# A change to a kernel

A Trainium2 kernel in Tile. Each change is traced through the code before it is run; then its result is given, and at the end why.

## The inputs

From the reference program:

~~~python
D_MODEL = 1024
BATCH = 1
SEQ = 256
DEPTH = 1
LRU_WIDTH = 512
LRU_BLOCKS = 8
LRU_BLOCK_DIM = LRU_WIDTH // LRU_BLOCKS
LRU_C = 8.0
CONV_WIDTH = 4
GDN_HEADS = 4
GDN_DK = 128
GDN_DV = 128
GDN_CHUNK = 64
SB_HEADS = 8
SB_DH = 64
SB_BLOCK = 128
GLA_HEADS = 4
GLA_DK = 128
GLA_DV = 128
GLA_GATE_RANK = 16
GLA_TAU = 16.0
GLA_CHUNK = 16
N_BRANCHES = 4
BRANCH_WIDTH = 512
N_EXPERTS = 16
N_GROUPS = 4
EXPERTS_PER_GROUP = N_EXPERTS // N_GROUPS
TOP_K = 2
D_EXPERT = 512
LN_EPS = 1e-5
NORM_EPS = 1e-6
DN_ALPHA = (2 * DEPTH) ** 0.25
DN_BETA = (8 * DEPTH) ** -0.25
IN_SPLITS = (
    LRU_WIDTH,
    3 * GDN_HEADS * GDN_DK,
    GDN_HEADS,
    GDN_HEADS,
    GDN_HEADS * GDN_DV,
    3 * SB_HEADS * SB_DH,
    GLA_HEADS * (2 * GLA_DK + GLA_DV),
    GLA_GATE_RANK,
    GLA_HEADS * GLA_DV,
    N_BRANCHES * D_MODEL,
)
D_IN = sum(IN_SPLITS)
_first_inputs = first_inputs
_narrow_inputs = first_inputs
DEPTH_2 = 2
N_MIXERS = 2
N_LAYERS_A = (DEPTH_2 + 1) // 2
def setup_inputs(seed=0):
    out = dict(first_inputs(seed))
    for name, value in second_inputs(seed + 1).items():
        if name != "x":
            out[name + "_2"] = value
    return out
def setup_inputs(seed=0):
    import zlib
    import numpy as np
    out = dict(_drawn_inputs(seed))
    spreads = {}
    factors = {'ada_b_2': 6.74,
     'pre_norm_2': 7.525,
     'post_norm_2': 8.0,
     'diff_lambda_2': 8.0,
     'diff_subln_2': 8.0}
    for name, (base, spread) in spreads.items():
        noise = np.random.default_rng([zlib.crc32(name.encode()), seed]).standard_normal(out[name].shape)
        drawn = base * np.exp(spread * noise) if base else spread * noise
        out[name] = __import__('jax').numpy.asarray(drawn.astype(out[name].dtype))
    for name, factor in factors.items():
        out[name] = (out[name] * factor).astype(out[name].dtype)
    return out
~~~

## The kernel

This version passes the check below. Parts that the changes do not touch are left out, as marked.

~~~python
import math
from contextlib import ExitStack, contextmanager
import numpy as np
import concourse.bass as bass
import concourse.bacc as bacc
import concourse.tile as tile
from concourse import mybir
from concourse.bass_utils import run_bass_kernel_spmd
from concourse.masks import make_identity
F32 = mybir.dt.float32
F32R = mybir.dt.float32r
BF16 = mybir.dt.bfloat16
I32 = mybir.dt.int32
AF = mybir.ActivationFunctionType
OP = mybir.AluOpType
PSUM = bass.MemoryType.PSUM
DRAM = bass.MemoryType.DRAM
P = 128
T = 256
D = 1024
KC = D // P
# ... lines 22 to 25 left out
def behind(tc, chain):
    with ExitStack() as c:
        for i in chain:
            c.enter_context(tc.issue_after(i))
        yield
SHIFT = {"whi": (0, 0x20, 0x08), "wlo": (0x38, 0x10, 0x30)}
class Weights:
    def __init__(self, tc, pool, n_raw=3, n_split=3, ahead=1):
        self.tc, self.nc, self.pool = tc, tc.nc, pool
        self.after = []
        self.splitting = True
        self.bufs = {"raw": n_raw, "whi": n_split, "wlo": n_split, "wex": 0, "rex": 0, "b4": 0, "wey": 0, "wez": 0, "wea": 0, "x": 0}
# ... lines 38 to 41 left out
        self.raw = {}
        self.split = {}
        self.next_dma = self.next_split = self.pos = self.low = 0
# ... lines 45 to 47 left out
        self.held = None
# ... lines 49 to 53 left out
        self.bufs[tag] = n
# ... lines 55 to 66 left out
    def _free(self, tag):
# ... lines 68 to 73 left out
        return j < (self.pos - 1 if self.slabs[j][0] == "ada" else self.low)
# ... lines 75 to 87 left out
    def _dma(self, j):
        kind, parts, a, b = self.slabs[j][:4]
        tag = self._raw_tag(j)
        if tag == "b4":
# ... lines 92 to 94 left out
            self.raw[j] = two = [self.pools[tag].tile([P, h, b], F32, name=tag, tag=tag, bufs=8) for _ in range(2)]
# ... lines 96 to 101 left out
        self.raw[j] = t
        tv = t[:, :a * b].rearrange("p (a b) -> p a b", a=a)
        with behind(self.tc, self.tenth if tag == "wez" else []):
            for sl, src in parts:
                p0, rows = sl[4] if len(sl) > 4 else 0, src.shape[0]
                ins = self.nc.sync.dma_start(out=tv[p0:p0 + rows, sl[0]:sl[1], sl[2]:sl[3]], in_=src).ins
        if j == 10:
            self.tenth = [ins]
# ... lines 110 to 112 left out
    def _split_ops(self, i):
# ... lines 114 to 120 left out
        for c0 in range(0, n, SPL):
            c1 = min(n, c0 + SPL)
            nc.scalar.activation(hi[:, c0:c1], t[:, c0:c1], AF.Copy)
            nc.vector.tensor_tensor(lo[:, c0:c1], t[:, c0:c1], hi[:, c0:c1].bitcast(F32), op=OP.subtract)
# ... lines 125 to 143 left out
    def next(self):
        while self.slabs[self.pos][0] == "ada":
            self.side(self.slabs[self.pos][4], self._take())
        return self._take()
    def side_some(self, n):
        while n and self.pos < len(self.slabs) and self.slabs[self.pos][0] == "ada":
            self.side(self.slabs[self.pos][4], self._take())
            n -= 1
    def group(self, n):
        self.held = self.pos
        r = [self.next() for _ in range(n)]
        self.held = None
        return r
    def retire(self, tag):
        assert self.hist[tag][-1][0] < self.pos
        self.bufs[tag] = 0
        return lambda shape, dt, name: self.pools[tag].tile(shape, dt, name=name, tag=tag, bufs=1)
    def hold(self):
        self.held = self.pos
    def release(self, last=False):
# ... lines 164 to 166 left out
        self.held = i + 1
        self.low = max(self.low, self.held)
# ... lines 169 to 171 left out
    def _take(self):
        i = self.pos
        self.pos += 1
        kind, parts, a, b = self.slabs[i][:4]
        self.n_used += kind == "split"
        self.low = max(self.low, i if self.held is None else self.held)
# ... lines 178 to 285 left out
def scaled(k, t, x, ss, xn):
    nc = k.nc
    r = rms(k, ss)
    k.chain = [nc.scalar.activation(xn[:, :512], x[:, t, :512], AF.Copy, scale=r).ins,
               nc.vector.tensor_scalar(xn[:, 512:], x[:, t, 512:], r, None, op0=OP.mult).ins]
    return xn
def xpose(k, t, xn, a, b, xT):
# ... lines 293 to 306 left out
    return [s.ins, v.ins]
def xsplit(k, t, xT):
    ts = slice(t * P, (t + 1) * P)
    for h in range(2):
        hs = slice(4 * h, 4 * h + 4)
        k.nc.scalar.activation(xT.h[:, hs, ts], xT.f[:, hs, ts], AF.Copy)
        k.nc.vector.tensor_tensor(xT.l[:, hs, ts], xT.f[:, hs, ts], xT.h[:, hs, ts].bitcast(F32), op=OP.subtract)
def xpose_plain(k, t, xn, xTh, xTl):
    nc = k.nc
    ts = slice(t * P, (t + 1) * P)
    for h in range(2):
# ... lines 318 to 322 left out
        c = [nc.scalar.activation(xTh[:, hs, ts], ps, AF.Copy).ins,
             nc.vector.tensor_tensor(xTl[:, hs, ts], ps, xTh[:, hs, ts].bitcast(F32), op=OP.subtract).ins]
    return c
def ln_params(nc, a, nm, t):
    for i, s in enumerate("gb"):
        src = a[f"{nm}_{s}"][0]
# ... lines 329 to 344 left out
def mixer_consts(k, cp, tp):
# ... lines 346 to 367 left out
    low = tp.tile([P, P], F32, name="low", tag="mc_low", bufs=1)
    nc.gpsimd.memset(low, 1.0)
    nc.gpsimd.affine_select(out=low, in_=low, pattern=[[-1, P]], compare_op=OP.is_gt, fill=0.0,
                            base=0, channel_multiplier=1)
    for l in range(6):
        nc.vector.scalar_tensor_tensor(k.lev[:, l], xf, float(2 << l), low, op0=OP.is_ge, op1=OP.mult)
    nc.vector.tensor_tensor(k.lev[:, 0:5], k.lev[:, 0:5], k.lev[:, 1:6], op=OP.subtract)
    k.lev0n = tp.tile([P, P], F32, name="lev0n")
    nc.gpsimd.memset(low, -1.0)
    nc.gpsimd.affine_select(out=low, in_=low, pattern=[[1, P]], compare_op=OP.is_gt, fill=0.0,
                            base=0, channel_multiplier=-1)
    nc.vector.scalar_tensor_tensor(k.lev0n, xf, 1.0, low, op0=OP.is_equal, op1=OP.mult)
# ... lines 380 to 389 left out
def mixer_slabs(w_in, w_branch, w_out):
# ... lines 391 to 397 left out
    (_, src), = parts
# ... lines 399 to 418 left out
class Mixer:
    def __init__(self, k, ctx, a, x, xTh, xTl):
# ... lines 421 to 425 left out
        self.pp = e(tc.tile_pool(name="mpers", bufs=1))
        self.tp = e(tc.tile_pool(name="mtmp", bufs=2))
# ... lines 428 to 451 left out
    def pst(self, tag, shape, bufs=2):
# ... lines 453 to 478 left out
    def conv(self, out, ps, w, nch, bias=None):
        nc = self.k.nc
        for c in range(nch):
            if bias is None:
                nc.scalar.activation(out[:, c], ps[:, c], AF.Copy, scale=w(3, c))
# ... lines 484 to 489 left out
        k, nc, pp, tp = self.k, self.k.nc, self.pp, self.tp
# ... lines 491 to 566 left out
    def gdn_in(self, later, then):
# ... lines 568 to 592 left out
        for _ in self.bg:
            pass
    def gdn_pre(self):
        k, nc, pp, tp = self.k, self.k.nc, self.pp, self.tp
# ... lines 597 to 603 left out
        nc.vector.tensor_tensor(ed, pg[:, 8:12], gcc[:, 0], op=OP.subtract)
# ... lines 605 to 609 left out
        for c in range(2):
# ... lines 611 to 613 left out
            for h in range(4):
                nc.vector.scalar_tensor_tensor(dt[:, c, h], gb[:, h], gcc[:, c, h:h + 1], k.neg, op0=OP.subtract, op1=OP.add)
# ... lines 616 to 621 left out
        for c in range(2):
            cs = slice(c * P, (c + 1) * P)
            bb = self.pst("gdn", [P, 4, P])
            for h in range(4):
                nc.tensor.transpose(bb[:, h], self.beta[:, c, h:h + 1].to_broadcast([P, P]), k.ident)
            da = self.b2([P, 4, P], "da")
            nc.vector.tensor_tensor(da, dt[:, c], bb, op=OP.mult)
# ... lines 629 to 640 left out
            nc.scalar.activation(TN[c], pt, AF.Copy)
        self.gs = dt, qd, ed, nbe, AT, TT, TN
    def gdn(self):
        k, nc, pp, tp = self.k, self.k.nc, self.pp, self.tp
        dt, qd, ed, nbe, AT, TT, TN = self.gs
        for l in range(1, 7):
            for c in range(2):
# ... lines 648 to 656 left out
                nc.vector.tensor_tensor(TT[c], TT[c], p3, op=OP.subtract)
                yield
                if l < 6:
# ... lines 660 to 662 left out
                    nc.scalar.activation(TN[c], p2, AF.Copy)
# ... lines 664 to 667 left out
        at = {}
# ... lines 669 to 706 left out
        nc.scalar.activation(oT[:, :, 0:P], po, AF.Copy)
# ... lines 708 to 711 left out
        R = self.b2([P, 4, P], "R")
# ... lines 713 to 724 left out
        nc.scalar.activation(oT[:, :, P:T], po, AF.Copy)
        self.g_o = oT
    def out_norm(self, oT, wcol, gate, yh, yl):
        k, nc, tp = self.k, self.k.nc, self.tp
        for h in range(0, 4, 2):
# ... lines 730 to 743 left out
            nc.scalar.activation(yh[:, hs], y, AF.Copy)
            nc.vector.tensor_tensor(yl[:, hs], y, yh[:, hs].bitcast(F32), op=OP.subtract)
# ... lines 746 to 751 left out
    def gla_in(self):
        nc, pp, tp = self.k.nc, self.pp, self.tp
# ... lines 754 to 756 left out
        for t, sc in ((self.lk, 1.0), (self.lq, 128 ** -0.5)):
            for s in range(2):
                ps = self.fm2()
                nc.scalar.activation(t[:, 2 * s:2 * s + 2], ps, AF.Copy, scale=sc)
# ... lines 761 to 763 left out
    def gla_gates(self):
        k, nc, pp, tp = self.k, self.k.nc, self.pp, self.tp
        bc = self.c4("l_bc")
        for hh in range(2):
# ... lines 768 to 778 left out
            nc.vector.scalar_tensor_tensor(u, u, 0.0, e, op0=OP.min, op1=OP.subtract)
# ... lines 780 to 789 left out
        nc.vector.tensor_tensor(el, lst, mid, op=OP.subtract)
# ... lines 791 to 795 left out
        nc.vector.tensor_tensor(d3, b3, mid.to_broadcast([P, 32, 32]), op=OP.subtract)
# ... lines 797 to 807 left out
    def gla(self):
        k, nc, pp, tp = self.k, self.k.nc, self.pp, self.tp
        at = self.k.b4.tile([P, 2, 4, P], F32, name="l_at", tag="b4", bufs=N4)
# ... lines 811 to 817 left out
        for c in range(2):
# ... lines 819 to 827 left out
            nc.scalar.activation(kd[:, c], pk, AF.Copy)
# ... lines 829 to 832 left out
        for c in range(2):
# ... lines 834 to 855 left out
            nc.scalar.activation(oT[:, :, c * P:(c + 1) * P], po, AF.Copy)
        self.l_o = oT
    def sb_qk(self, i):
# ... lines 859 to 862 left out
        self.k.nc.scalar.activation(t[:, 2 * s:2 * s + 2], self.fm2(), AF.Copy, scale=sc)
# ... lines 864 to 868 left out
    def sb_exp(self):
# ... lines 870 to 872 left out
        for q in range(4):
# ... lines 874 to 884 left out
            self.last = nc.scalar.activation(e, e, AF.Exp, scale=-1.0).ins
            self.zs.append(zs)
            self.sp.append(e)
    def sb(self, yh, yl):
        k, nc = self.k, self.k.nc
        with behind(k.tc, [self.last]):
            self.lru_ln()
            for e in self.sp:
                last = nc.scalar.activation(e, e, AF.Ln, bias=1.0).ins
        for q, (zs, e) in enumerate(zip(self.zs, self.sp)):
            nc.vector.scalar_tensor_tensor(e, zs, 0.0, e, op0=OP.max, op1=OP.add)
            for s in range(2):
# ... lines 897 to 899 left out
                nc.vector.tensor_tensor(zs[:, s], zs[:, s], cps, op=OP.subtract)
# ... lines 901 to 909 left out
            nc.scalar.activation(yh[:, q], po, AF.Copy)
            nc.vector.tensor_tensor(yl[:, q], po, yh[:, q].bitcast(F32), op=OP.subtract)
    def lru_in(self):
        tp = self.tp
# ... lines 914 to 919 left out
    def lru(self, yh, yl):
        k, nc, tp, xc = self.k, self.k.nc, self.tp, self.xc
# ... lines 922 to 948 left out
        nc.scalar.activation(yh, xc, AF.Copy)
        nc.vector.tensor_tensor(yl, xc, yh.bitcast(F32), op=OP.subtract)
    def merge(self, n, y, then=None):
        k, nc, tp = self.k, self.k.nc, self.tp
# ... lines 953 to 978 left out
    def run(self, later, then):
        k, nc, tp = self.k, self.k.nc, self.tp
# ... lines 981 to 1001 left out
        for _ in self.bg:
# ... lines 1003 to 1010 left out
        for c in range(0, KC, 2):
            cs = slice(c, c + 2)
            src = accs[c // 4][:, c % 4:c % 4 + 2]
            nc.scalar.activation(mh[:, cs], src, AF.Copy)
            nc.vector.tensor_tensor(ml[:, cs], src, mh[:, cs].bitcast(F32), op=OP.subtract)
def mixer_out(k, mh, ml, yps):
    nc = k.nc
    def chunk(t, i, wv):
        ts = slice(t * P, (t + 1) * P)
        wh, wl = wv
        for c, j in cj(2, i == 3):
            kc = 2 * i + c
            js = slice(j * 512, (j + 1) * 512)
            mm3(nc, yps(t, j), mh[:, kc, ts], ml[:, kc, ts], wh[:, c, js], wl[:, c, js], kc == 0, kc == KC - 1)
# ... lines 1025 to 1027 left out
def layer_norm(k, v, w, scr, ax, y, yscale, g, b, out, mid=None, scaled=None):
# ... lines 1029 to 1048 left out
    return mu, last.ins
E = 16
# ... lines 1051 to 1056 left out
def moe_slabs(wg, wu, wd):
    out = []
    raw = lambda w, r: ("raw",) + rows_slab(w, r, r + 1 * RB * P)[1:]
    for q in range(0, E, 2):
# ... lines 1061 to 1066 left out
def router_consts(k, a):
    nc, cp = k.nc, k.consts
    wr = cp.tile([P, KC, 2 * E], F32, name="wr")
# ... lines 1070 to 1073 left out
def router_bias(k, bcol, psum_tile):
    nc = k.nc
    pb = psum_tile([P, E])
    for kc in range(KC):
        nc.tensor.matmul(pb, bcol[:, kc:kc + 1].to_broadcast([P, P]), k.router[0][:, kc, 0:E], start=kc == 0, stop=kc == KC - 1)
    k.lnw = k.consts.tile([P, E], F32, name="lnw")
    nc.vector.tensor_copy(k.lnw, pb)
class Router:
    def __init__(self, k, pool, x):
# ... lines 1083 to 1085 left out
        self.fold = tile([P, E], "fold")
        k.nc.gpsimd.memset(self.fold, 0.0)
        for i in range(0, P, 32):
            k.nc.gpsimd.tensor_copy(self.fold[i:i + E], k.ident[i:i + E, i:i + E])
        self.lg = tile([P, 2, P], "rt_lg")
        self.sc, self.bi, self.sel, self.pos = (tile([P, 2, E], "rt_" + n) for n in ("sc", "bi", "sel", "pos"))
# ... lines 1092 to 1097 left out
    def logits(self, t, w):
        k, nc = self.k, self.k.nc
        xT = self.lp.tile([P, KC, P], F32, name="wT", tag="wT", bufs=1)
        for h in range(2):
# ... lines 1102 to 1105 left out
            if h:
                self.evac = nc.scalar.activation(xT[:, 4 * h:4 * h + 4], pt, AF.Copy).ins
# ... lines 1108 to 1114 left out
        self.pf = k.bank([P, E], "pf")
        self.folded = nc.tensor.matmul(self.pf, self.lg[:, t], self.fold, start=True, stop=True).ins
    def score(self, t, r):
        nc, sc = self.k.nc, self.sc[:, t]
        nc.vector.scalar_tensor_tensor(sc, self.pf, r, self.k.lnw, op0=OP.mult, op1=OP.add)
        self.last_act = nc.scalar.activation(sc, sc, AF.Sigmoid).ins
    def pick(self, t):
# ... lines 1122 to 1129 left out
        V.max(out=gm, in_=gs)
        V.memset(gm[:, 1:8], HUGE)
        V.match_replace(out=gs, in_to_replace=gm, in_values=gs, imm_value=2 * HUGE)
        V.tensor_scalar(gs, gs, HUGE, -BIG, op0=OP.is_le, op1=OP.mult)
        V.tensor_tensor(b4, b4, gs[:, 0:4].unsqueeze(2).to_broadcast([P, 4, 4]), op=OP.add)
        V.max(out=em, in_=bi)
        V.memset(em[:, 2:8], HUGE)
        V.match_replace(out=bi, in_to_replace=em, in_values=bi, imm_value=2 * HUGE)
        self.picked = V.tensor_scalar(self.sel[:, t], bi, HUGE, None, op0=OP.is_gt).ins
    def halves(self, t, xh, xl):
        x, V = self.x, self.k.nc.vector
        r = self.k.nc.scalar.activation(xh[:, t], x[:, t], AF.Copy).ins
        for c in range(0, D, 256):
            cs = slice(c, c + 256)
            V.tensor_tensor(xl[:, t, cs], x[:, t, cs], xh[:, t, cs].bitcast(F32), op=OP.subtract)
        return r
    def place(self, t):
        k, nc = self.k, self.k.nc
        pc = k.bank([P, E], "pc")
        if t:
            nc.tensor.matmul(pc, k.ones, self.sel[:, 0], start=True, stop=False)
        pe = nc.tensor.matmul(pc, k.incl, self.sel[:, t], start=t == 0, stop=True).ins
        nc.vector.tensor_tensor(self.pos[:, t], self.sel[:, t], pc, op=OP.mult)
        nc.vector.tensor_scalar(self.pos[:, t], self.pos[:, t], -1.0, None, op0=OP.add)
        self.chain = [self.last_act, pe, self.onehot(t, 0)]
    def onehot(self, t, g):
        sh = [P, 4, CAP]
        es = slice(4 * g, 4 * g + 4)
        if t == 0:
            self.G[g] = self.pool.tile([P, 2, 4, CAP], F32R, name="G", tag="G", bufs=2)
        return self.k.nc.vector.tensor_tensor(self.G[g][:, t], self.it[:, None, :].to_broadcast(sh),
                                              self.pos[:, t, es].unsqueeze(2).to_broadcast(sh), op=OP.is_equal).ins
def moe(k, ctx, a, new_x, xh, xl, yps, R, gbpool):
    nc, tc, W = k.nc, k.tc, k.W
    e_ = ctx.enter_context
    pp = e_(tc.tile_pool(name="moep", bufs=1))
    tp = e_(tc.tile_pool(name="moet", bufs=2))
    mm = k.bank
    sc, sel, pos = R.sc, R.sel, R.pos
    AX = mybir.AxisListType.X
    V = nc.vector
    tile = lambda shape, name: pp.tile(shape, F32, name=name)
    comb = pp.tile([P, 2, E], F32, name="comb")
    def weights():
        V.tensor_tensor(comb, sel, sc, op=OP.mult)
        s = tile([P, 2, 1], "ws")
        V.tensor_reduce(out=s[:, :, 0], in_=comb, op=OP.add, axis=AX)
        V.reciprocal(s, s)
        V.tensor_tensor(comb, comb, s.to_broadcast([P, 2, E]), op=OP.mult)
    NQ = E // 2
    GT = {}
    cg = tile([P, NQ], "cg")
    XG = {}
    pend, ys = [], []
    cnti = []
    def gather(q, k0=0, k1=KC):
        if k0 == 0:
            XG[q] = tp.tile([P, KC, 4, CAP], F32, name="xg", tag="xg", bufs=1)
        for kc in range(k0, k1, 2):
            pg = mm([P, 2, 4, CAP], "pgx")
            for c in range(2):
                ks = slice((kc + c) * P, (kc + c + 1) * P)
                n = 0
                for src in (xh, xl):
                    for t in range(2):
                        nc.tensor.matmul(pg[:, c], src[:, t, ks], R.G[q][:, t], start=n == 0, stop=n == 3)
                        n += 1
            if kc % 4:
                nc.vector.tensor_copy(XG[q][:, kc:kc + 2], pg)
            else:
                nc.scalar.activation(XG[q][:, kc:kc + 2], pg, AF.Copy)
    def side(q):
        G = R.G[q // 2].bitcast(F32)
        es = slice(2 * q % 4, 2 * q % 4 + 2)
        pg = mm([P, 2], "pcg")
        for t in range(2):
            nc.tensor.matmul(pg, G[:, t, es], comb[:, t, 2 * q:2 * q + 2], start=t == 0, stop=t == 1)
        for i in range(2):
            rs = slice(i * 64, (i + 1) * 64)
            nc.vector.tensor_copy(cg[rs, q:q + 1], pg[rs, i:i + 1])
# ... lines 1210 to 1216 stand in the diff
        nc.tensor.matmul(pn, k.ones, sel[:, 0], start=True, stop=False)
        nc.tensor.matmul(pn, k.ones, sel[:, 1], start=False, stop=True)
        cnt = tile([P, 1], "cnt")
        V.tensor_reduce(out=cnt, in_=pn, op=OP.max, axis=AX)
        cnti = pp.tile([1, 1], I32, name="cnti")
        V.tensor_copy(cnti, cnt[0:1])
        return cnti
    def pair_mm(out, lh, r, c, start, stop):
        for i in range(2):
            ins = nc.tensor.matmul(out[i * 64:i * 64 + 64], lh[i], r[i][c], start=start, stop=stop, tile_position=(0, 64 * i)).ins
        return ins
    def up(q, half=None, then=None):
        xg = XG[q // 2]
        pw = [mm([P, FE], "pg"), mm([P, FE], "pu")]
        for b in range(KC // RB):
            for w in range(2):
                r = W.group(2)
                if not ys:
                    ys.append(W.retire("wey"))
                for c in range(RB):
                    kc = b * RB + c
                    last = pair_mm(pw[w], [xg[:, kc, (2 * q + i) % 4] for i in range(2)], r, c, kc == 0, kc == KC - 1)
                if half and b == 0 and w == 1:
                    half()
        if then:
            then()
        side(q)
        with behind(tc, [last]):
            scatter(0)
        h = tp.tile([P, FE], F32, name="h", tag="h", bufs=1)
        nc.scalar.activation(h, pw[0], AF.Silu)
        nc.vector.scalar_tensor_tensor(h, h, cg[:, q:q + 1], pw[1], op0=OP.mult, op1=OP.mult)
        pt = mm([P, 4, P], "pht")
        for c in range(4):
            last = nc.tensor.transpose(pt[:, c], h[:, c * P:(c + 1) * P], k.ident).ins
        with behind(tc, [last]):
            scatter(1)
        hT = tp.tile([P, 4, P], F32, name="hT", tag="hT", bufs=1)
        nc.scalar.activation(hT[:, 0:2], pt[:, 0:2], AF.Copy)
        nc.vector.tensor_copy(hT[:, 2:4], pt[:, 2:4])
        return hT
    def dn(q, hT, x):
        pd = [mm([P, 512], f"pd{j}") for j in range(2)]
        for b in range(2):
            r = W.group(2)
            for j in range(2):
                for c in range(2):
                    fc = 2 * b + c
                    pair_mm(pd[j], [hT[:, fc, i * 64:i * 64 + 64] for i in range(2)],
# ... lines 1266 to 1279 stand in the diff
        q = pend.pop() if t else pend[0]
        lt_ = GT[q][:, t * P:(t + 1) * P]
        for j in range(2):
            for i in range(2):
                nc.tensor.matmul(yps(t, j), lt_, ys[0][:, j, i], start=q == i == 0, stop=q == NQ - 1 and i == 1)
    def group(g):
        for t in range(2):
            R.onehot(t, g)
    def rest():
        with behind(tc, R.chain):
            weights()
            group(1)
    with behind(tc, R.chain):
# ... lines 1293 to 1301 stand in the diff
            hT = up(q)
        dn(q, hT, x)
        if q == OVQ:
            cnti.append(count())
        if q % 2 and q + 1 < NQ:
            gather(q // 2 + 1)
            if q // 2 + 2 < NQ // 2:
                group(q // 2 + 2)
        if q == NQ - 2:
            x = new_x()
            for t in range(2):
                V.tensor_tensor(x[:, t], xh[:, t].bitcast(F32), xl[:, t].bitcast(F32), op=OP.add)
            gb = gbpool.tile([P, 2, D], F32, name="ln2gb", tag="xTh", bufs=1)
            ln_params(nc, a, "ln2", gb)
        if q == FINQ and k.late:
            k.late()
    return x, gb, tp.tile([P, D], BF16, name="lnscr", tag="hT", bufs=1)
def overflow(k, a, cnti, pos, comb, x, xT, h, w, cm):
    nc, tc = k.nc, k.tc
    n = nc.values_load(cnti[0:1, 0:1], min_val=0, max_val=T)
    w2 = w.rearrange("p (a b) n -> p a (b n)", a=2)
    with tc.If(n > CAP):
        for t in range(2):
            for g in range(0, KC, 4):
                pt = k.bank([P, 4, P], "ovt")
                for c in range(4):
                    nc.tensor.transpose(pt[:, c], x[:, t, (g + c) * P:(g + c + 1) * P], k.ident)
                nc.vector.tensor_copy(xT[:, g:g + 4, t * P:(t + 1) * P], pt)
        nc.vector.scalar_tensor_tensor(cm, pos, float(CAP), comb, op0=OP.is_ge, op1=OP.mult)
        nc.vector.tensor_scalar(cm, cm, 1.0 / ALPHA, None, op0=OP.mult)
        for e in range(E):
            for t in range(2):
                for f in range(4):
                    p2 = []
                    for nm in ("w_gate", "w_up"):
                        p2.append(k.bank([P, P], "ov" + nm))
                        for i in range(0, KC, 4):
                            nc.sync.dma_start(out=w, in_=a[nm][0][e].rearrange("(k p) n -> p k n", p=P)[:, i:i + 4, f * P:(f + 1) * P])
                            for kc in range(i, i + 4):
                                nc.tensor.matmul(p2[-1], w[:, kc - i], xT[:, kc, t * P:(t + 1) * P], start=kc == 0, stop=kc == KC - 1)
                    nc.scalar.activation(h[:, f], p2[0], AF.Silu)
                    nc.vector.tensor_tensor(h[:, f], h[:, f], p2[1], op=OP.mult)
                for j in range(4):
                    js = slice(j * 256, (j + 1) * 256)
                    py = k.bank([P, 256], "ovy")
                    for i in range(0, 4, 2):
                        nc.sync.dma_start(out=w2, in_=a["w_down"][0][e].rearrange("(k p) n -> p k n", p=P)[:, i:i + 2, js])
                        for f in range(i, i + 2):
                            nc.tensor.matmul(py, h[:, f], w2[:, f - i], start=f == 0, stop=f == 3)
                    nc.vector.scalar_tensor_tensor(x[:, t, js], py, cm[:, t, e:e + 1], x[:, t, js], op0=OP.mult, op1=OP.add)
DFF = 2752
NF = (DFF + P - 1) // P
TAIL = 4
LAST = DFF // 256 * 256
HALF = DFF - LAST - P
def ffn_slabs(wg, wu, wd):
    out = []
    for f0 in range(0, LAST, 256):
        two = [cols_slab(wg, f0, f0 + 256), cols_slab(wu, f0, f0 + 256)]
        out += [keep(v) for v in two] if f0 == 0 else two
    g, u = (w.rearrange("(k p) n -> p k n", p=P) for w in (wg, wu))
    out.append(("split", [((0, KC, 0, P + HALF), g[:, :, LAST:]), ((0, KC, P + HALF, 2 * P), u[:, :, LAST + P:])], KC, 2 * P))
    out.append(cols_slab(wu, LAST, LAST + P))
    for r0, r1 in down_order():
        out.append(rows_slab(wd, r0, r1))
    return out
def down_order():
    n = (NF + 1) // 2
    order = [(2 * P * j, min(DFF, 2 * P * (j + 1))) for j in range(n)]
    return order[:1] + order[-1:] + order[1:-1]
def ffn(k, xT, yps):
    nc, W = k.nc, k.W
    hh = k.hp.tile([P, NF, T], F32R, name="hh", tag="hh", bufs=1)
    hl = k.hp.tile([P, NF - 1, T], F32R, name="hl", tag="hl", bufs=1)
    def evac(pg, pu, fs, ts):
        n = fs.stop - fs.start
        w = ts.stop - ts.start
        sg = k.tmp.tile([P, 2, T], F32, name="sg", tag="t512", bufs=3)[:, :n, :w]
        h = k.tmp.tile([P, 2, T], F32, name="h", tag="t512", bufs=3)[:, :n, :w]
        nc.scalar.activation(sg, pg, AF.Silu)
        nc.vector.tensor_tensor(h, sg, pu, op=OP.mult)
        nc.scalar.activation(hh[:, fs, ts], h, AF.Copy)
        nc.vector.tensor_tensor(hl[:, fs, ts], h, hh[:, fs, ts].bitcast(F32), op=OP.subtract)
    W.hold()
    raw = [W.next(), W.next()]
    for t in range(2):
        ts = slice(t * P, (t + 1) * P)
        ps = [k.ybank().rearrange("p (c n) -> p c n", n=P)[:, :2] for _ in range(2)]
# ... lines 1390 to 1423 left out
    nc.scalar.activation(hh[two[1], NF - 1], h[two[1]], AF.Copy)
    nc.vector.tensor_tensor(hh[two[0], NF - 1], h[two[1]], hh[two[1], NF - 1].bitcast(F32), op=OP.subtract)
    evac(pc[:, 0:1], pu, slice(NF - 2, NF - 1), slice(0, T))
    down(k, hh, hl, yps, down_order())
def down(k, hh, hl, yps, order):
    nc, W = k.nc, k.W
    n = len(order)
    def chunk(t, i, wv):
# ... lines 1432 to 1434 left out
        for c, j in cj(nch, i == n - 1):
# ... lines 1436 to 1438 left out
            if fc == NF - 1:
                nc.tensor.matmul(yps(t, j), hh[:, fc, ts], wh[:, c, js], start=False, stop=False)
                nc.tensor.matmul(yps(t, j), hh[:, fc, ts], wl[:, c, js], start=False, stop=False)
            else:
                mm3(nc, yps(t, j), hh[:, fc, ts], hl[:, fc, ts], wh[:, c, js], wl[:, c, js],
# ... lines 1444 to 1533 left out
def rope(k, tp, v, t, cs, n):
# ... lines 1535 to 1543 left out
    nc.vector.tensor_tensor(x1, m[0], m[1], op=OP.subtract)
    nc.vector.tensor_tensor(x2, m[2], m[3], op=OP.add)
def proj_tm(k, xT, out, c0, n):
    nc = k.nc
    wh, wl = k.W.next()
    for t in range(2):
# ... lines 1550 to 1553 left out
        nc.scalar.activation(out[:, t, c0:c0 + n], ps, AF.Copy)
def proj_head(k, xT, parts):
    nc, W = k.nc, k.W
    W.hold()
    raw = [W.next() for _ in parts]
    for t in range(2):
        ts = slice(t * P, (t + 1) * P)
        for i, (out, c0, n) in enumerate(parts):
# ... lines 1562 to 1564 left out
            nc.scalar.activation(out[:, t, c0:c0 + n], ps, AF.Copy)
# ... lines 1566 to 1569 left out
def out_proj(k, oh, ol, yps):
    nc = k.nc
    def chunk(t, i, wv):
        ts = slice(t * P, (t + 1) * P)
        for c, j in cj(2, i == 3):
            kc = 2 * i + c
            js = slice(j * 512, (j + 1) * 512)
            mm3(nc, yps(t, j), oh[:, kc, ts], ol[:, kc, ts], wv[0][:, c, js], wv[1][:, c, js], kc == 0, kc == KC - 1)
# ... lines 1578 to 1592 left out
def dsa(k, ctx, a, xT, cs, yps):
    nc, tc = k.nc, k.tc
    e_ = ctx.enter_context
    pp = e_(tc.tile_pool(name="dsap", bufs=1))
    tp = e_(tc.tile_pool(name="dsat", bufs=2))
    mm = k.bank
# ... lines 1599 to 1649 left out
    for t in range(2):
# ... lines 1651 to 1653 left out
        for hh in range(2):
# ... lines 1655 to 1658 left out
            nc.scalar.activation(qT[:, 4 * hh:4 * hh + 4], pt, AF.Copy, scale=0.125)
        for g in range(4):
# ... lines 1661 to 1674 left out
            for st in range(t + 1):
# ... lines 1676 to 1681 left out
                else:
                    nc.scalar.activation(pT, pt, AF.Copy)
# ... lines 1684 to 1687 left out
            nc.scalar.activation(oh[:, gs, ts], po, AF.Copy)
            nc.vector.tensor_tensor(ol[:, gs, ts], po, oh[:, gs, ts].bitcast(F32), op=OP.subtract)
# ... lines 1690 to 1693 left out
    out_proj(k, oh, ol, yps)
def diff(k, ctx, a, xT, cs, subln, yps, layer=1):
    nc, tc = k.nc, k.tc
    e_ = ctx.enter_context
    pp = e_(tc.tile_pool(name="difp", bufs=1))
    tp = e_(tc.tile_pool(name="dift", bufs=2))
    k.hp = pp
    mm = k.bank
# ... lines 1702 to 1711 left out
    nc.vector.tensor_tensor(nlam, ls[:, 1:2], ls[:, 0:1], op=OP.subtract)
# ... lines 1713 to 1719 left out
    def qk(c, kq):
        for t in range(2):
# ... lines 1722 to 1726 left out
            if c < 1024:
                nc.scalar.activation(qT[:, b:b + 4, t * P:(t + 1) * P], pt, AF.Copy, scale=0.125)
            else:
                nc.scalar.activation(kT[:, b:b + 4, t * P:(t + 1) * P], pt, AF.Copy)
# ... lines 1731 to 1769 left out
    def values(t, hp, aT):
# ... lines 1771 to 1778 left out
        nc.scalar.activation(O[t][:, 2 * hp:2 * hp + 2], po, AF.Copy)
# ... lines 1780 to 1782 left out
    def finish(t):
# ... lines 1784 to 1787 left out
        for hh in range(2):
# ... lines 1789 to 1792 left out
            nc.scalar.activation(oh[:, hs, ts], pt, AF.Copy, scale=subs)
            nc.vector.scalar_tensor_tensor(ol[:, hs, ts], pt, subs, oh[:, hs, ts].bitcast(F32), op0=OP.mult, op1=OP.subtract)
# ... lines 1795 to 1804 left out
    out_proj(k, oh, ol, yps)
# ... lines 1806 to 1850 left out
            self.bias[name] = self.pool.tile([NR, P], F32, name="ab", tag="ab", bufs=3)
# ... lines 1852 to 1981 left out
class Kern:
# ... lines 1983 to 1985 left out
    def ytiles(self):
        y = {}
        def yps(t, j):
            if (t, j) not in y:
                y[t, j] = self.ybank()
            return y[t, j]
        return yps
    def ybank(self):
        return self.psum.tile([P, 512], F32, name="y", tag="y", bufs=4)
    def warm(self, n, ps=None):
        if ps is None:
            ps = self.bank([P, P], "warm")
        for _ in range(n):
            self.nc.tensor.matmul(ps, self.ident, self.ident, start=True, stop=True)
    def bank(self, shape, name):
        return self.psum.tile(shape, F32, name=name, tag="mm", bufs=self.nmm)
def tile_kernel(ctx, tc, a, out):
# ... lines 2003 to 2007 left out
    k.wp = e(tc.tile_pool(name="wp", bufs=1))
    k.act = e(tc.tile_pool(name="act", bufs=1))
    adp = e(tc.tile_pool(name="adp", bufs=1))
# ... lines 2011 to 2030 left out
        k.psum = c.enter_context(tc.tile_pool(name="psum0", bufs=1, space=PSUM))
# ... lines 2032 to 2042 left out
    with ExitStack() as c:
# ... lines 2044 to 2047 left out
        pos = []
        def later():
            pos.append(load_pos(k, adp, a["positions_2"]))
# ... lines 2051 to 2059 left out
    k.psum = e(tc.tile_pool(name="psum", bufs=1, space=PSUM))
    A.psum_tile = lambda s: k.bank(s, "adps")
    with moe_ctx as c:
        c.enter_context(b4)
        flat = [v.rearrange("p a b -> p (a b)").rearrange("p (t d) -> p t d", t=2) for v in (xTh, xTl)]
        R = Router(k, c.enter_context(tc.tile_pool(name="route", bufs=1)), x)
        k.W.extra("wez", c.enter_context(tc.tile_pool(name="wez", bufs=1, side="right")), NEZ)
        with ExitStack() as c1:
# ... lines 2068 to 2072 left out
            yps = k.ytiles()
            def done(t):
# ... lines 2075 to 2083 left out
                layer_norm(k, x[:, t], w, scr, x[:, t], [yps(t, 0), yps(t, 1)], 0.5 / ALPHA, gb[:, 0], gb[:, 1], x[:, t], lambda u: R.logits(t, u), scaled)
                R.place(t)
            k.tile_done = done
            mixer_out(k, xTh, xTl, yps)
# ... lines 2088 to 2096 left out
        yps = k.ytiles()
        cs = []
        def late():
            A.finish()
            A.finish_gate()
            with behind(tc, R.chain):
                cs.append(rope_tables(k, adp, pos[0]))
        k.late = late
        k.W.splitting = False
        x, gb, scr = moe(k, c, a, new_x, *flat, yps, R, k.act)
        w = k.act.tile([P, 2, D], F32, name="ln2w", tag="xTl", bufs=1)
        def ln2(t):
            return layer_norm(k, x[:, t], w[:, t], scr, x[:, t], [yps(t, 0), yps(t, 1)], 1.0 / ALPHA, gb[:, 0], gb[:, 1], x[:, t])[1]
# ... lines 2110 to 2129 left out
def packed(inp):
# ... lines 2131 to 2139 left out
    wr = np.zeros((P, KC, 2 * E), np.float32)
    wr[:, :, :E] = f("w_router").reshape(KC, P, E).transpose(1, 0, 2)
# ... lines 2142 to 2162 left out
~~~

## The check

Each version is built for the chip and then run in the instruction-level simulator with its race detector on. The run must end, and the outputs must be finite and agree with the reference within bounds. A version can fail by a data race, a semaphore race, a deadlock, NaN or inf, wrong values, a read of memory that it has not written, or a refusal by the build. The simulator fills memory that was never written with NaN and refuses most reads of bytes that still belong to an earlier tile. Tile gives a tile its slot at its first write; tiles of one tag take their slots in the order in which the code first writes them, while other ready work may be reordered; a deadlock over slots is found when the kernel is built.

## Change 1, to the kernel above

~~~diff
--- before.py
+++ after.py
@@ -1210,7 +1210,7 @@
         pt = mm([P, T], "pgt")
         for t in range(2):
             nc.tensor.transpose(pt[:, t * P:(t + 1) * P], G[:, t, es].rearrange("p e c -> p (e c)"), k.ident)
-        GT[q] = tp.tile([P, T], F32R, name="GT", tag="GT", bufs=2)
+        GT[q] = tp.tile([P, T], F32, name="GTl", tag="GTl", bufs=1) if q == NQ - 1 else tp.tile([P, T], F32R, name="GT", tag="GT", bufs=2)
         nc.scalar.activation(GT[q], pt, AF.Copy)
     def count():
         pn = mm([P, E], "pn")
@@ -1266,14 +1266,21 @@
                             [[u[:, j * 512:(j + 1) * 512] for u in v] for v in r], c, fc == 0, fc == 3)
         if q == 0:
             ys[0] = ys[0]([P, 2, 2, 512], F32R, "ys")
+        if q == NQ - 1:
+            whole = [tp.tile([P, 512], F32, name="whole", tag="whole", bufs=2) for _ in range(2)]
+            for j in range(2):
+                nc.scalar.activation(whole[j], pd[j], AF.Copy)
+            for t in range(2):
+                for j in range(2):
+                    nc.tensor.matmul(yps(t, j), GT[q][:, t * P:(t + 1) * P], whole[j], start=False, stop=True)
+            h, w = (tp.tile([P, 4, P], F32, name="ov" + n, tag=n, bufs=1) for n in ("hT", "h"))
+            overflow(k, a, cnti[0], pos, comb, x, tp.tile([P, KC, T], F32, name="ov", tag="xg", bufs=1), h, w, tile([P, 2, E], "ovc"))
+            return
         for j in range(2):
             yh, yl = ys[0][:, j, 0], ys[0][:, j, 1]
             nc.scalar.activation(yh, pd[j], AF.Copy)
             nc.vector.tensor_tensor(yl, pd[j], yh.bitcast(F32), op=OP.subtract)
         pend.append(q)
-        if q == NQ - 1:
-            scatter(0)
-            scatter(1)
     def scatter(t):
         if not pend:
             return
@@ -1293,9 +1300,6 @@
         gather(0, 0, KC // 2)
     x = None
     for q in range(NQ):
-        if q == NQ - 1:
-            h, w = (tp.tile([P, 4, P], F32, name="ov" + n, tag="ov" + n, bufs=1) for n in ("hT", "h"))
-            overflow(k, a, cnti[0], pos, comb, x, tp.tile([P, KC, T], F32, name="ov", tag="ov", bufs=1), h, w, tile([P, 2, E], "ovc"))
         if q == 0:
             hT = up(q, lambda: gather(0, KC // 2, KC), rest)
         else:
~~~

### Trace

1. The hunks in order.
 - `side`: for q == NQ-1 the tile `GT[q]` becomes F32 with tag "GTl", bufs=1. Other q keep F32R, tag "GT", bufs=2.
 - `dn`: for q == NQ-1 two F32 tiles "whole" [P, 512] receive `pd[0]` and `pd[1]`. Four matmuls go into `yps(t, j)` with start=False, stop=True. The overflow call now stands here, its tiles under tags "hT", "h" and "xg", followed by `return`.
 - End of `dn`: the final `scatter(0)` and `scatter(1)` for the last pair are gone.
 - Main loop: the overflow call before `up(NQ-1)` and its tags "ovhT", "ovh", "ov" are gone.

2. Loop values. E = 16 gives NQ = 8, so the last pair is q = 7. Trip q = 0: `pend` is empty, both scatters in `up` return, `dn` retires "wey" into `ys[0]`, writes yh/yl, and appends 0. Trip q = 3: `up` runs side(3), then scatter(0) peeks at pend[0] = 2 and scatter(1) pops it; `dn` appends 3. Trip q = 7: `up` scatters 6 and empties `pend`; `dn(7)` returns before `pend.append(q)`. Each pair therefore reaches y exactly once: 0 to 6 through scatter, 7 through `whole`.

3. Are the accumulation groups opened and closed properly? The open is `start=q == i == 0`, once per (t, j) at q = 0. Scatter's stop needs q == NQ-1, which no longer happens there. The new matmuls carry `stop=True`, one per (t, j), all four combinations. Each y tile is [P, 512] F32, 2048 bytes, one whole bank, so no other group's start clears its bits; the Trainium skill's PSUM page says a matmul without first_mm adds where the bit is set, and q = 0 set it on all 128 partitions and 512 columns. Matmuls complete in program order on that engine, and all writes to one y tile are dependent accesses, so 6 lands before 7.

4. Operand legality of the new matmul. lhsT is `GT[7][:, t*P:(t+1)*P]`, F32 [128, 128]; rhs is `whole[j]`, F32 [128, 512]. Both sides are plain F32, so no F32R operand lacks a rounding producer. The moving width of 512 is at the limit and the output fits one bank. Plain F32 pairs with 512 columns already appear in `up`'s `pair_mm`, where `xg` and h are F32. An F32 product added to a bank begun by F32R products is still an fp32 sum.

5. Contraction meaning. `pt` holds the transpose of `G[:, t, es]` viewed as (e c) = 2 × 64 = 128 rows, since `cg` is filled by halves of 64. `whole[j]` has rows 0–63 for expert 0 of the pair and 64–127 for expert 1, because `pair_mm` writes `out[i*64:i*64+64]`. The rows agree. The old yh + yl sum to `pd`; a single F32 copy carries the same value. `cg` has already been multiplied into h in `up`. The value is unchanged to within rounding.

6. Writes before reads for the new names. `GT[7]` is written whole by `nc.scalar.activation(GT[q], pt, AF.Copy)` in side(7), called from up(7) ahead of dn(7). `whole[j]` is written whole from `pd[j]`, whose two 64-row halves are closed at fc == 3. Nothing reads it unwritten.

7. Could the overflow call miss an argument? `dn(q, hT, x)` already carries x; x was bound at q == NQ-2 = 6 after dn(6). `cnti[0]` comes from OVQ; the value is in left-out lines, but the earlier code read `cnti[0]` at the top of trip 7, so it was appended by trip 6. `pos`, `comb`, `a` and `tile` are closures of `moe`. The names h and w become locals of `dn`, and the printed body uses neither elsewhere.

8. Slot turnover for "xg", bufs=1. XG[3] is created by gather(3) after trip 5 (q % 2 and q + 1 < 8) and last read by the up(7) matmuls. The overflow tile [P, 8, 256] F32 is 8192 bytes; xg is 8 × 4 × 64 × 4 = 8192 bytes. No later gather occurs, since 7 + 1 < 8 is false. The release depends only on matmuls written earlier.

9. Slot turnover for "hT" and "h". hT(7) is last read by the `pd` matmuls, written above the new code; `ovhT` follows, then `lnscr` (1024 × 2 = 2048 bytes) at the return. h(7) is last read by the four transposes in up(7), then `ovh`. All are 2048 bytes. Does any holder wait on a later one? The overflow body reads neither hT(7) nor h(7) nor XG[3], so no cycle forms. If the branch is skipped, `lnscr` is still written by the layer norm before use.

10. PSUM banks inside the `If`. The tag "mm" rotates; `pd` is freed by the two ScalarE copies, which precede the `If` in code and do not depend on it. Banks asked for inside the block are released by instructions in the block. For these tiles Tile orders an evacuation against a later matmul on the same bank, so the two do not meet.

11. Ordering of x. Overflow reads x for `ovt` and then adds into x; the only later printed reader is `ln2`, after `moe` returns. xh and xl space is reused by `gb` at trip 6, and overflow touches neither. The DMAs into w alternate with matmuls through one tile, with dependencies tracked.

12. Space. Removed tags: 8192 + 2048 + 2048 bytes. Added: GTl 1024, whole 2 × 2048. The net falls by 7168 bytes per partition.

13. Weighing. The riskiest new access is the overflow block writing slots of "xg", "hT" and "h"; it closes on the last readers, `pair_mm` in up(7) and dn(7) and the four transposes in up(7), being written before the call. The deferred y close is sealed by `stop=True` over all (t, j). Weight prefetch around the moved `If` lies in left-out lines and leaves a small residue. The forecast is a pass.

Verdict before the run: it passes the check (chance of passing: 84 in 100).

### Result

The version passed the check. It also gave the right result on a Trainium2 chip.

## Why change 1 passed

A near version deadlocked:

~~~text
DeadlockException: Deadlock detected!
Tile ovt_6410 (needed by I-6409, BassTileConditionalBlock from kernel.py::1326) is waiting for a slot of tag 'mm' of pool 'psum' (bufs=4); only 2 of that tag's slots are held (by pd0_6373, pd1_6374), but this control-flow block can't start until as many are free as its body uses.
Tile rex_10784 (needed by I-10785, InstDMACopy from kernel.py::107) is waiting for a slot of tag 'rex' (without tag= or offset=, a tile's tag is its name) of pool 'rex' (bufs=1); all of that tag's slots are held by rex_6276.
[cut]
~~~

From that version to this one:

~~~diff
--- before.py
+++ after.py
@@ -1211,5 +1211,5 @@
         for t in range(2):
             nc.tensor.transpose(pt[:, t * P:(t + 1) * P], G[:, t, es].rearrange("p e c -> p (e c)"), k.ident)
-        GT[q] = tp.tile([P, T], F32R, name="GT", tag="GT", bufs=2)
+        GT[q] = tp.tile([P, T], F32, name="GTl", tag="GTl", bufs=1) if q == NQ - 1 else tp.tile([P, T], F32R, name="GT", tag="GT", bufs=2)
         nc.scalar.activation(GT[q], pt, AF.Copy)
     def count():
@@ -1268,17 +1268,18 @@
             ys[0] = ys[0]([P, 2, 2, 512], F32R, "ys")
         if q == NQ - 1:
-            h, w = (tp.tile([P, 4, P], F32, name="ov" + n, tag="ov" + n, bufs=1) for n in ("hT", "h"))
-            overflow(k, a, cnti[0], pos, comb, x, tp.tile([P, KC, T], F32, name="ov", tag="ov", bufs=1), h, w, tile([P, 2, E], "ovc"))
-            ov = nc.cur_bb.bb.instructions[-1]
+            whole = [tp.tile([P, 512], F32, name="whole", tag="whole", bufs=2) for _ in range(2)]
+            for j in range(2):
+                nc.scalar.activation(whole[j], pd[j], AF.Copy)
+            for t in range(2):
+                for j in range(2):
+                    nc.tensor.matmul(yps(t, j), GT[q][:, t * P:(t + 1) * P], whole[j], start=False, stop=True)
+            h, w = (tp.tile([P, 4, P], F32, name="ov" + n, tag=n, bufs=1) for n in ("hT", "h"))
+            overflow(k, a, cnti[0], pos, comb, x, tp.tile([P, KC, T], F32, name="ov", tag="xg", bufs=1), h, w, tile([P, 2, E], "ovc"))
+            return
         for j in range(2):
             yh, yl = ys[0][:, j, 0], ys[0][:, j, 1]
             nc.scalar.activation(yh, pd[j], AF.Copy)
-            low = nc.vector.tensor_tensor(yl, pd[j], yh.bitcast(F32), op=OP.subtract).ins
-            if q == NQ - 1:
-                tc.add_manual_dep(low, ov.name, mybir.DependencyInfo(mybir.DependencyClass.NoSync, mybir.DependencyReason.DATA), reason="issue_after")
+            nc.vector.tensor_tensor(yl, pd[j], yh.bitcast(F32), op=OP.subtract)
         pend.append(q)
-        if q == NQ - 1:
-            scatter(0)
-            scatter(1)
     def scatter(t):
         if not pend:
~~~

The place most easily broken is the turnover of tag "mm" around `tc.If(n > CAP)`. Just before `overflow` is called in trip q = 7, `pd[0]` and `pd[1]` sit in two of that tag's four slots. The deciding rule comes from the message: a control-flow block cannot start until as many slots are free as its body uses, and with two held this block could not start.

`nc.scalar.activation(whole[j], pd[j], AF.Copy)` is now the last reader of each `pd[j]`. It is written before the call and carries no edge from the block, so both slots come free first. The y matmuls then read `whole[j]`, and `return` skips the later yh/yl reads.

The near version called `overflow` first. Its `tc.add_manual_dep(low, ov.name, ...)` put the subtraction that reads `pd[j]`, and so the release of `pd[j]`, behind the block's instruction, while the block needed those slots. The message names exactly pd0_6373 and pd1_6374 as the holders. The wait on tag 'rex' is likely a consequence; the message does not link the two.

The trace in hindsight. The forecast was right. Step 10 decided it: the two ScalarE copies free `pd` and "do not depend on it", the block.

Step 2 is false in "`dn` retires "wey" into `ys[0]`": `up` does that with `ys.append(W.retire("wey"))`; `dn` only calls the returned function to get the tile. Step 4 is wrong to give h as an operand of `up`'s `pair_mm`: the operands there are `xg` and the weights `r`, while h goes to the transposes. Step 11 is false in "xh and xl space is reused by `gb` at trip 6": `gb` takes tag "xTh" only; "xTl" goes to `ln2w` after `moe` returns.

Step 13 ranked the slots of "xg", "hT" and "h" above the "mm" slots, where the near version failed. The sums recount: 12288 bytes removed, 5120 added, 7168 net. Step 7's OVQ and step 13's prefetch doubt rested on left-out lines; the pass settles both for this version.

To carry over. When a Tile control-flow block is moved among PSUM users, list the tiles of its tags that are live at that point and check that each one's last reader can run before the block, with no manual dependency behind it.
